# A change to a kernel

A Trainium2 kernel in Tile for eight cores. Each change is traced through the code before it is run; then its result is given, and at the end why.

## The inputs

From the reference program:

~~~python
D_MODEL = 1024
BATCH = 1
SEQ = 256
DEPTH = 2
GRID_W = 64
CTX_LEN = 256
EPS = 1e-6
ROPE_THETA = 10000.0
Q_BLOCK = 128
N_MOD = 6
CHUNK = 128
A_GROUPS = 4
A_WIDTH = 512
A_HEAD = A_WIDTH // A_GROUPS
B_WIDTH = 512
POOL_WINDOWS = (2, 4, 8, 16)
B_GROUP = B_WIDTH // len(POOL_WINDOWS)
AB_IN = 2 * A_WIDTH + B_WIDTH
AB_OUT = A_WIDTH + B_WIDTH
HEAD_DIM = 64
C_HEADS = 8
C_KV_HEADS = 2
C_Q = C_HEADS * HEAD_DIM
C_KV = C_KV_HEADS * HEAD_DIM
D_HEADS = 8
D_NOPE = 64
D_ROPE = 32
D_V = 64
Q_RANK = 384
KV_RANK = 256
OFF_KC = C_Q
OFF_VC = OFF_KC + C_KV
OFF_CQ = OFF_VC + C_KV
OFF_CKV = OFF_CQ + Q_RANK
OFF_KR = OFF_CKV + KV_RANK
CD_IN = OFF_KR + D_ROPE
CD_OUT = C_HEADS * HEAD_DIM + D_HEADS * D_V
D_FF = 2816
N_EXPERTS = 8
TOP_K = 2
D_FF_EXPERT = 2816
kernel_name = "hybrid_diffusion_prefix_trunk"
_drawn_inputs = setup_float32
def setup_float32(seed: int = 0) -> dict:
    key = jax.random.key(0)
    ks = iter(jax.random.split(key, 32))
    n_even = (DEPTH + 1) // 2
    n_odd = DEPTH // 2
    D = D_MODEL
    def nrm(shape, scale):
        return scale * jax.random.normal(next(ks), shape, jnp.float32)
    def gain(shape):
        return 1.0 + 0.1 * jax.random.normal(next(ks), shape, jnp.float32)
    return {
        "x": nrm((BATCH, SEQ, D), 1.0),
        "c": nrm((BATCH, D), 1.0),
        "ctx": nrm((BATCH, CTX_LEN, D), 1.0),
        "c_ctx": nrm((D,), 1.0),
        "ada_w": nrm((DEPTH, D, N_MOD * D), D ** -0.5),
        "ada_b": nrm((DEPTH, N_MOD * D), 0.02),
        "ab_w_in": nrm((n_even, D, AB_IN), D ** -0.5),
        "a_v_gain": gain((n_even, A_WIDTH)),
        "a_w_s": nrm((n_even, A_GROUPS, CHUNK, CHUNK), CHUNK ** -0.5),
        "a_b_s": gain((n_even, A_GROUPS, CHUNK)),
        "b_w_pool": nrm((n_even, len(POOL_WINDOWS), B_GROUP, B_GROUP), B_GROUP ** -0.5),
        "b_scale": gain((n_even, B_WIDTH)),
        "ab_w_out": nrm((n_even, AB_OUT, D), AB_OUT ** -0.5),
        "ffn_w_gate": nrm((n_even, D, D_FF), D ** -0.5),
        "ffn_w_up": nrm((n_even, D, D_FF), D ** -0.5),
        "ffn_w_down": nrm((n_even, D_FF, D), D_FF ** -0.5),
        "cd_w_in": nrm((n_odd, D, CD_IN), D ** -0.5),
        "c_q_gain": gain((n_odd, HEAD_DIM)),
        "c_k_gain": gain((n_odd, HEAD_DIM)),
        "d_cq_gain": gain((n_odd, Q_RANK)),
        "d_ckv_gain": gain((n_odd, KV_RANK)),
        "d_w_uq": nrm((n_odd, Q_RANK, D_HEADS * (D_NOPE + D_ROPE)), Q_RANK ** -0.5),
        "d_w_ukv": nrm((n_odd, KV_RANK, D_HEADS * (D_NOPE + D_V)), KV_RANK ** -0.5),
        "cd_w_out": nrm((n_odd, CD_OUT, D), CD_OUT ** -0.5),
        "moe_router": nrm((n_odd, D, N_EXPERTS), D ** -0.5),
        "moe_w_gate": nrm((n_odd, N_EXPERTS, D, D_FF_EXPERT), D ** -0.5),
        "moe_w_up": nrm((n_odd, N_EXPERTS, D, D_FF_EXPERT), D ** -0.5),
        "moe_w_down": nrm((n_odd, N_EXPERTS, D_FF_EXPERT, D), D_FF_EXPERT ** -0.5),
        "final_gain": gain((D,)),
    }
def setup_float32(seed=0):
    import zlib
    import numpy as np
    out = dict(_drawn_inputs(seed))
    spreads = {}
    factors = {'c_q_gain': 8.0, 'c_k_gain': 7.016, 'd_cq_gain': 3.794}
    for name, (base, spread) in spreads.items():
        noise = np.random.default_rng([zlib.crc32(name.encode()), seed]).standard_normal(out[name].shape)
        drawn = base * np.exp(spread * noise) if base else spread * noise
        out[name] = __import__('jax').numpy.asarray(drawn.astype(out[name].dtype))
    for name, factor in factors.items():
        out[name] = (out[name] * factor).astype(out[name].dtype)
    return out
def setup_inputs():
    return {k: jnp.asarray(v).astype(jnp.bfloat16) for k, v in setup_float32(0).items()}
~~~

## The kernel

This version passes the check below. Parts that the changes do not touch are left out, as marked.

~~~python
import numpy as np
import concourse.bass as bass
from concourse import mybir
BF = mybir.dt.bfloat16
F32 = mybir.dt.float32
H = mybir.dt.float16
I32 = mybir.dt.int32
ACT = mybir.ActivationFunctionType
OP = mybir.AluOpType
AX = mybir.AxisListType
G = [list(range(8))]
A8 = ("core_a", "core_b", "hbm")
EPS = 1e-6
NE = 8
FS = 352
MT = [(0, 128), (128, 128), (256, 96)]
MX = [0, 128, 224]
def input_shard_spec():
    return {
        "ada_w": (None, None, A8),
        "ada_b": (None, A8),
        "a_w_s": (None, None, ("core_b", "hbm"), None),
# ... lines 23 to 45 left out
def _rope(rot):
    ax = rot // 2
    t = np.arange(256)
    inv = 10000.0 ** (-np.arange(0, ax, 2, dtype=np.float32) / ax)
    ang = np.concatenate([(t // 64)[:, None] * inv, (t % 64)[:, None] * inv], -1).astype(np.float32)
    return np.cos(ang), np.sin(ang)
# ... lines 52 to 64 left out
def kernel(tc, ins, outs):
    nc = tc.nc
    V, S, T, P = nc.vector, nc.scalar, nc.tensor, nc.gpsimd
# ... lines 68 to 72 left out
    def sbpool(name, **kw):
        p = tc.sbuf_pool(name=name, bufs=1, **kw)
        es.append(p)
        return p.__enter__()
# ... lines 77 to 79 left out
    def phase(name):
        if cur[0] is not pers:
            es.pop().__exit__(None, None, None)
        cur[0] = sbpool(name, reuse_waits="tile") if name else pers
    psp = tc.psum_pool(name="ps", bufs=8)
    pp = psp.__enter__()
    def bank(dt=F32):
        return pp.tile([128, 512 if dt == F32 else 1024], dt, name="bank", tag="bank")
    PERS = set("cm zero iota1 iotaf eps dum xc s16a s16b vrow rtb gqk rtr ident triu onesD ones1 ct cth sil silf vec mine0 mine1 mt0 mt1 mods0 mods1 "
               "sc1_0 sc2_0 sc1_1 sc2_1 xT tmp sq hN rb h2 h1 rtf hb hm lg top nv0 ex".split())
    nrs = [0]
    def table(f, src=None):
        return S.activation(dum[:], eps[0:1, 0:1] if src is None else src, f, bias=eps[0:1, 0:1], scale=0.0)
    def rsq(dst, src, after=None):
        nrs[0] += 1
        t = at(list(dst.shape), F32, f"rsq{nrs[0]}")
        i = S.activation(t[:], src, ACT.Sqrt, bias=eps[0:dst.shape[0], 0:1])
        if after is not None:
            tc.add_manual_dep(i.ins, after.ins.name, NOSYNC, reason="table order")
        V.reciprocal(dst, t[:])
    def wt(shape, off, name, dt=BF):
        return wp.tile(shape, dt, name=name, tag=name, offset=off)
    def at(shape, dt, name, **kw):
        return (pers if name in PERS else cur[0]).tile(shape, dt, name=name, tag=name, **kw)
# ... lines 104 to 111 left out
    NOSYNC = mybir.DependencyInfo(mybir.DependencyClass.NoSync, mybir.DependencyReason.DATA)
    SYNC = mybir.DependencyInfo(mybir.DependencyClass.Sync, mybir.DependencyReason.DATA)
    gate = [None]
    depth = [2]
    def ldw(out, in_):
        i = ld(out=out, in_=in_)
        if gate[0] is not None:
            tc.add_manual_dep(i.ins, gate[0].ins.name, SYNC, reason="bulk load behind the exchange")
        if len(bulk) >= depth[0]:
            tc.add_manual_dep(i.ins, bulk[-depth[0]].ins.name, SYNC, reason="bulk load depth")
        bulk.append(i)
    def lds(out, in_):
        i = ld(out=out, in_=in_)
        tc.add_manual_dep(i.ins, bulk[-1].ins.name, NOSYNC, reason="small load behind the bulk load")
    xd, cd_ = ins["x"], ins["ctx"]
    vrow = at([96, 128], BF, "vrow")
    def lds2(out, in_):
        lds(out, in_)
    la = nc.scalar.dma_start
    GU = 11328
    DN = 6144
# ... lines 133 to 143 left out
    def kp(src):
        return src.rearrange("(k p) n -> p k n", p=128)
# ... lines 146 to 150 left out
    def rows(p):
        return nc.s_assert_within(32 * p - 8 + 8 * ((7 - p) // 7) - 8 * (p // 7), 0, 208), nc.s_assert_within(128 * (p // 4), 0, 128)
    def own(p):
        return nc.s_assert_within(8 - 8 * ((7 - p) // 7) + 8 * (p // 7), 0, 16)
    def vload(a, b, src, q=nc.sync.dma_start):
        q(out=vrow[a:b, :], in_=src.rearrange("(k p) -> k p", p=128))
# ... lines 157 to 165 left out
    for q, p, src, tt in chunks:
        q(out=tt[:], in_=src[0, bass.ds(rows(p)[1], 128), :])
    ldw(out=w_ada0[:, 4:8, :], in_=kp(ada[0, 512:1024, :]))
    for v, (q, p, src, tt) in enumerate(chunks):
        q(out=th[48 * v:48 * v + 48, :], in_=src[0, bass.ds(rows(p)[0], 48), :])
    win = ins["ab_w_in"]
    def ld_in(i):
        for h in range(2):
            ldw(out=w_in[i][:, 4 * h:4 * h + 4, :], in_=kp(win[0, 512 * h:512 * h + 512, 512 * i:512 * i + 512]))
    w_gu = [wt([128, 16 * FS], e * GU, f"w_gu{e}") for e in range(NE)]
    w_dn = [wt([128, 3, 1024], 8 * GU + e * DN, f"w_dn{e}") for e in range(NE)]
    def ld_down(dst, src):
        ldw(out=dst[:, 0:2, :], in_=src[0:256, :].rearrange("(m p) n -> p m n", p=128))
        ldw(out=dst[0:96, 2, :], in_=src[256:352, :])
    def ld_gu(es_, parts=(0, 1)):
        for e in es_:
            for a in parts:
                nm = ("moe_w_gate", "moe_w_up")[a]
                ldw(out=w_gu[e][:, 8 * FS * a:8 * FS * a + 8 * FS].rearrange("p (k n) -> p k n", k=8), in_=kp(ins[nm][0, e]))
    ld_in(1)
    idh = cm[:, 0:128]
    ident = at([128, 128], BF, "ident")
    V.tensor_copy(ident[:], cm[:, 0:128])
    triu = at([128, 128], BF, "triu")
    onesD = at([128, 128], BF, "onesD")
    V.memset(onesD[:], 1.0 / 1024)
    zero = at([128, 128], BF, "zero")
    V.memset(zero[:], 0.0)
    ones1 = at([128, 128], BF, "ones1")
    V.memset(ones1[:], 1.0)
    iota1 = at([128, 256], BF, "iota1")
    P.iota(iota1[:], [[1, 256]], base=1, channel_multiplier=0, allow_small_or_imprecise_dtypes=True)
    iotaf = at([128, 512], H, "iotaf")
    P.iota(iotaf[:], [[1, 512]], base=1, channel_multiplier=0, allow_small_or_imprecise_dtypes=True)
    vt_ps = bank(BF)
    T.transpose(vt_ps[:, 0:16], vrow[0:16, :], ident[0:16, 0:16])
# ... lines 202 to 205 left out
    table(ACT.Sqrt, cth[0:1, 0:1])
    V.tensor_scalar(cth[:], cth[:], 0.5, 0.5, OP.mult, OP.add)
    V.tensor_mul(ct[:], ct[:], cth[:])
    sil = at([128, 8, 4], BF, "sil")
# ... lines 210 to 219 left out
    def warm(n, after, bk_=None):
        ps = bank() if bk_ is None else bk_
        for i in range(n):
            m_ = T.matmul(ps[:], zero[:], iotaf[:], start=True, stop=True)
            tc.add_manual_dep(m_.ins, after.ins.name, SYNC, reason="clock keep-alive")
    mis = []
    def ada_mods(l, w):
        ps = bank()
        pv = ps[:, 0:24].rearrange("p (i v) -> p i v", v=4)
        T.matmul(ps[:, 0:24], zero[:], iotaf[:, 0:24], start=True, stop=False, skip_group_check=True)
        for k in range(8):
            for i in range(6):
                T.matmul(pv[:, i, :], w[:, k, 128 * i:128 * i + 128], sil[:, k, :], start=False, stop=(k == 7), skip_group_check=True)
        m = at([128, 6, 2], F32, f"mine{l}")
        t = at([128, 6, 2], F32, f"mt{l}")
        vb = vec[:, 16 + 6 * l:22 + 6 * l].unsqueeze(2).to_broadcast([128, 6, 2])
        V.tensor_add(t[:], pv[:, :, 2:4], vb)
        mi = V.tensor_add(m[:], pv[:, :, 0:2], t[:])
# ... lines 238 to 240 left out
        M = every[:].rearrange("p r (i v) -> p (r i) v", v=2)
# ... lines 242 to 246 left out
    def xchg(out, in_, src=None, **kw):
        with tc.collective(replica_groups=G, shared_outs=[out], sems=1) as cc:
            (recv,) = cc.sems
            inc = cc.remote_dma_broadcast_einops(out, in_, remote_sem=recv, **kw)
            gate[0] = src or cc.last_trigger
            cc.wait_inc(recv, inc, acquire=[out])
    def xchg2(outs_, ins_, src=None, **kw):
        with tc.collective(replica_groups=G, shared_outs=[o[:] for o in outs_], sems=2) as cc:
            incs = [cc.remote_dma_broadcast_einops(o[:], i, remote_sem=r, **kw) for o, i, r in zip(outs_, ins_, cc.sems)]
            gate[0] = src or cc.last_trigger
            for o, r, n in zip(outs_, cc.sems, incs):
                cc.wait_inc(r, n, acquire=[o[:]])
    def gather(out, in_, pat, src=None, **kw):
        xchg(out, in_, src, repeat=pat, **kw)
    def a2a(out, in_, src=None, pat="R p S f -> S p R f"):
        xchg(out, in_, src, rearrange=pat)
# ... lines 263 to 266 left out
    def msq(i):
        t, n = tiles[i]
        return S.activation(junk[0:n, :], t[0:n, :], ACT.Square, scale=1.0 / 32, accum_out=ms[0:n, i:i + 1])
# ... lines 270 to 280 left out
    pt = at([96, 4, 64], H, "pt")
    lds(pt[:], c_pool[bass.ds(pid, 1), :, :, :].rearrange("a p g t -> (a p) g t"))
    bsb = at([128, 4, 32], BF, "bsb")
    lds(bsb[:], ins["a_b_s"][0:1].flatten().partition_broadcast(128).rearrange("a (g p) -> a g p", g=4))
# ... lines 285 to 294 left out
    def token_t(i):
# ... lines 296 to 298 left out
        tc.add_manual_dep(ti.ins, mis[0].ins.name, NOSYNC, reason="modulation vectors first")
        pst = bank(H)
        pv = pst[:].rearrange("p (k t) -> p k t", k=8)
        for k in range(8):
            T.transpose(pv[:, k, 0:n], tn[0:n, 128 * k:128 * k + 128], idh[0:n, 0:n])
        if i:
            S.copy(out=hCH[i][:], in_=pv[:, :, 0:n])
        else:
            V.tensor_copy(hCH[i][:], pv[:, :, 0:n])
# ... lines 308 to 318 left out
    V.tensor_copy(xT[:].rearrange("p k (v t) -> p k v t", v=2),
                  pv[:, :, 0:96].rearrange("p k (v t) -> p k v t", v=2)[:, :, :, bass.ds(own(nc.vector.partition_id()), 32)])
    hH = hCH[2][:].rearrange("p k (v t) -> p k v t", v=2)
    def mod1(ap, k, v, eng):
        sc, sh = m0["sc1"][:, k, v:v + 1], m0["sh1"][:, k, v:v + 1]
        if eng == 2:
            P.tensor_scalar(ap, ap, sc, sh, OP.mult, OP.add)
        elif eng:
            S.activation(ap, ap, ACT.Identity, bias=sh, scale=sc)
        else:
            V.tensor_scalar(ap, ap, sc, sh, OP.mult, OP.add)
    for v in range(2):
        for k in range(8):
# ... lines 332 to 346 left out
    for g in range(4):
        for k in range(8):
            T.matmul(pu[:, g, :], w_in[0][:, k, 128 * g:128 * g + 128], hH[:, k, :, bass.ds(oT_, 32)], start=(k == 0), stop=(k == 7), skip_group_check=True)
    ug = at([128, 4, 64], F32, "ug")
    ugi = S.activation(ug[:], pu, ACT.Gelu)
# ... lines 352 to 364 left out
    zb = at([96, 512], H, "zb")
    S.copy(out=zb[:], in_=psz[0:96, :])
    cat = at([128, 8, 64], H, "cat")
    psp_ = bank()
    ppv = psp_[:, 0:256].rearrange("p (g t) -> p g t", g=4)
    for g in range(4):
        T.matmul(ppv[:, g, :], zb[:, 128 * g:128 * g + 128], pt[:, g, :], start=True, stop=True, skip_group_check=True)
    pool_t = at([128, 4, 64], H, "pool_t")
    S.copy(out=pool_t[:], in_=ppv)
    wsv = at([128, 2, 4, 32], H, "wsv")
    for v in range(2):
# ... lines 376 to 378 left out
    for g in range(4):
        for v in range(2):
            T.matmul(psv[:, g, v, :], vg[v][:, 128 * g:128 * g + 128], wsv[:, v, g, :], start=True, stop=True, skip_group_check=True)
    sb = at([128, 4, 2, 32], F32, "sb")
    for g in range(4):
        V.scalar_tensor_tensor(sb[:, g], psv[:, g], vgain[:, g:g + 1], bsb[:, g, :].unsqueeze(1).to_broadcast([128, 2, 32]), OP.mult, OP.add)
    V.tensor_mul(cat[:, 0:4, :], sb[:].rearrange("p g v t -> p g (v t)"), ug[:])
    psy = bank()
    pyv = psy[:, 0:256].rearrange("p (g t) -> p g t", g=4)
    for g in range(4):
        T.matmul(pyv[:, g, :], wpl[:, g, :], pool_t[:, g, :], start=True, stop=True, skip_group_check=True)
    V.tensor_mul(cat[:, 4:8, :], pyv, bscale.unsqueeze(2).to_broadcast([128, 4, 64]))
    tmp = at([128, 8, 64], F32, "tmp")
    def vb(a):
        return a.unsqueeze(3).to_broadcast([128, 8, 2, 32])
    def v4(a):
        return a.rearrange("p k (v t) -> p k v t", v=2)
# ... lines 396 to 400 left out
    def resid(pss_, g, n=64, sc=None, st=None, np_=4, out=None, sh=None, wm=(0, 0)):
        st = bank() if st is None else st
        w = 8 // np_
        def bc(a, q):
            if n == 64:
                return a[:, q, :].unsqueeze(3).to_broadcast([128, q.stop - q.start, 2, 32])
            return a[:, q, 0:1].to_broadcast([128, q.stop - q.start, 32])
        def v4(a, q):
            return a[:, q, 0:n].rearrange("p k (v t) -> p k v t", v=2) if n == 64 else a[:, q, 0:n]
# ... lines 410 to 422 left out
        for h in (0, 4):
            q = slice(h, h + 4)
            last[0] = V.tensor_mul(hN[:, q, 0:n], xc[:, q, 0:n], rb[:, 0:n].unsqueeze(1).to_broadcast([128, 4, n]))
            if sh is not None:
                last[0] = V.tensor_add(v4(hN if out is None else out, q), v4(hN, q), bc(sh, q))
    pm2 = [bank(), bank()]
    for b_ in pm2:
        T.matmul(b_[:, 0:256], zero[:], iotaf[:, 0:256], start=True, stop=False, skip_group_check=True)
    for kh in (0, 4):
        for j in range(8):
            for k in range(kh, kh + 4):
                T.matmul(pm2[j // 4][:, 64 * (j % 4):64 * (j % 4) + 64], w_out[:, k, 128 * j:128 * j + 128], cat[:, k, :], start=False, stop=(k == 7), skip_group_check=True)
    h2 = at([128, 8, 64], H, "h2")
    resid(pm2, m0["g1"], 64, m0["sc2"], out=h2, sh=m0["sh2"], wm=(0, 9))
    table(ACT.Silu, rb[0:1, 0:1])
    warm(4, last[0])
    phase("ph_ffn")
# ... lines 440 to 449 left out
    rtb = at([64, 192], F32, "rtb")
    lds(rtb[:], c_rope[bass.ds(pid, 1), :, :].rearrange("a p t -> (a p) t"))
    gqk = at([64, 4, 64], BF, "gqk")
    for i, nm in enumerate(("c_q_gain", "c_k_gain")):
        g = ins[nm][0:1, :].flatten().partition_broadcast(64)
        lds(gqk[:, 2 * i, :], g)
        lds(gqk[:, 2 * i + 1, 0:32], g[:, 32:64])
# ... lines 457 to 462 left out
    for m, (o, n) in enumerate(MT):
        pg, pu_ = bank(), bank()
        for w, ps in ((w_fg, pg), (w_fu, pu_)):
            for k in range(8):
                T.matmul(ps[0:n, :], w[:, k, o:o + n], H2v[k // 4][:, :, k % 4, :], start=(k == 0), stop=(k == 7))
        S.activation(sg[0:n, :], pg[0:n, :], ACT.Silu)
        V.tensor_mul(fact[0:n, m, :], sg[0:n, :], pu_[0:n, :])
    table(ACT.Sqrt, fact[0:1, 2, 0:1])
# ... lines 471 to 474 left out
    for hf in range(2):
        for j in range(4 * hf, 4 * hf + 4):
# ... lines 477 to 480 left out
            if j % 2:
                pi = S.copy(out=part[hf][:, :, j % 4, :], in_=src)
            else:
                V.tensor_copy(part[hf][:, :, j % 4, :], src)
# ... lines 485 to 489 left out
    for hf in range(2):
        ps = bank()
        for r in range(8):
            T.matmul(ps[:, 0:256], idh, fr[hf][:, r, :], start=(r == 0), stop=(r == 7))
        psf.append(ps)
        if hf == 0:
# ... lines 496 to 498 left out
    for h0, hn, gi in ((0, 8, 0), (8, 2, 2)):
        for z in range(2):
            P.tensor_mul(tabs[:, z, h0:h0 + hn, :], rtb[:, 64 * z:64 * z + 64].unsqueeze(1).to_broadcast([64, hn, 64]),
                         gqk[:, gi + z, :].unsqueeze(1).to_broadcast([64, hn, 64]))
    vr3 = bank(BF)
    T.transpose(vr3[:, 0:13], vrow[64:77, :], ident[64:77, 64:77])
# ... lines 505 to 509 left out
    tc.add_manual_dep(ci.ins, last[0].ins.name, NOSYNC, reason="late load")
# ... lines 511 to 527 left out
    S.activation(cn[:, 384:640], zA[:, 0:256], ACT.Copy, scale=st1[:, 11:12])
    S.copy(out=krs[:], in_=zA[:, 256:288])
    zn = at([64, 10, 64], H, "zn")
    sqr = at([64, 10, 64], H, "sqr")
    qi = [None]
    def qk_norm(z, a, b):
        qi[0] = S.activation(sqz[:, a:b, :], z, ACT.Square, scale=0.125)
        V.tensor_reduce(st1[:, a:b], sqz[:, a:b], AX.X, OP.add)
        rsq(st1[:, a:b], st1[:, a:b])
        V.tensor_mul(zn[:, a:b], z, st1[:, a:b].unsqueeze(2).to_broadcast([64, b - a, 64]))
        V.tensor_mul(sqr[:, a:b, 0:32], zn[:, a:b, 32:64], tabs[:, 1, a:b, 0:32])
        V.tensor_mul(sqr[:, a:b, 32:64], zn[:, a:b, 0:32], tabs[:, 1, a:b, 32:64])
        V.tensor_mul(zn[:, a:b], zn[:, a:b], tabs[:, 0, a:b])
    qk_norm(zC[:, 0:128].rearrange("p (h d) -> p h d", d=64), 8, 10)
    P.tensor_add(pk[:, :, 64:128].rearrange("p (a b) d -> p a b d", a=2), zn[:, 8:10].unsqueeze(2).to_broadcast([64, 2, 4, 64]),
                 sqr[:, 8:10].unsqueeze(2).to_broadcast([64, 2, 4, 64]))
    pst = bank(H)
    pv = pst[:].rearrange("p (k t) -> p k t", k=16)
    for k in range(5):
        T.transpose(pv[:, k, :], cn[:, 128 * k:128 * k + 128], idh[0:64, 0:64])
    for k in range(4, 8):
        T.matmul(zD, h1[:, k, :], w_cd[:, k, 0:512], start=False, stop=(k == 7))
    cnT = at([128, 5, 64], H, "cnT")
    V.tensor_mul(cnT[:], pv[:, 0:5, :], vec[:, 48:53].unsqueeze(2).to_broadcast([128, 5, 64]))
    qd = []
    for a in range(2):
# ... lines 554 to 566 left out
    P.tensor_mul(krr[:, 1, :], krs[:], rtb[:, 128:160])
    P.tensor_add(pk[:, :, 352:384], krr[:, 0:1, :].to_broadcast([64, 8, 32]), krr[:, 1:2, :].to_broadcast([64, 8, 32]))
    qk_norm(zD.rearrange("p (h d) -> p h d", d=64), 0, 8)
    ai = V.tensor_add(pk[:, :, 0:64], zn[:, 0:8], sqr[:, 0:8])
    ci = S.copy(out=pk[:, :, 128:192].rearrange("p (a b) d -> p a b d", a=2),
           in_=zC[:, 128:256].rearrange("p (a d) -> p a d", a=2).unsqueeze(2).to_broadcast([64, 2, 4, 64]))
    tc.add_manual_dep(ci.ins, qi[0].ins.name, NOSYNC, reason="norms first")
    qr = at([64, 8, 2, 32], F32, "qr")
    qs = at([64, 8, 32], F32, "qs")
    def rt(a, b):
        return rtb[:, a:b].unsqueeze(1).to_broadcast([64, 8, b - a])
    for a in range(2):
        q4 = slice(4 * a, 4 * a + 4)
        S.copy(out=qs[:, q4], in_=qd[a][:, :, 64:96])
        S.copy(out=pk[:, q4, 192:256], in_=qd[a][:, :, 0:64])
    P.tensor_mul(qr[:, :, 0, 0:16], qs[:, :, 16:32], rt(160, 176))
    P.tensor_mul(qr[:, :, 0, 16:32], qs[:, :, 0:16], rt(176, 192))
    P.tensor_mul(qr[:, :, 1, :], qs[:], rt(128, 160))
    ri_ = V.tensor_add(pk[:, :, 256:288], qr[:, :, 0, :], qr[:, :, 1, :])
    tc.add_manual_dep(ri_.ins, ai.ins.name, NOSYNC, reason="last on the path")
    for a in range(2):
        q4 = slice(4 * a, 4 * a + 4)
        S.copy(out=pk[:, q4, 384:448], in_=kvp[a][:, :, 64:128])
        pi = S.copy(out=pk[:, q4, 288:352], in_=kvp[a][:, :, 0:64])
    rk = at([64, 8, 448], H, "rk")
    ti = table(ACT.Exp, pk[0:1, 7, 288:289])
# ... lines 593 to 601 left out
    for r in range(8):
        T.transpose(pq[:, 64 * r:64 * r + 64], rk[:, r, 0:128], idh[0:64, 0:64])
    qT = [at([64, 256], H, "qT0"), at([96, 256], H, "qT1")]
    kT = [at([64, 512], H, "kT0"), at([96, 512], H, "kT1")]
    V.tensor_copy(qT[0][:].rearrange("p (r t) -> p r t", r=8), pq[0:64, 0:512].rearrange("p (r t) -> p r t", r=8)[:, :, 0:32])
    S.copy(out=kT[0][:], in_=pq[64:128, 0:512])
    pq, pk_ = bank(H), bank(H)
    for r in range(8):
        T.transpose(pq[0:96, 32 * r:32 * r + 32], rk[0:32, r, 192:288], idh[0:32, 0:32])
    for r in range(8):
        T.transpose(pk_[0:96, 64 * r:64 * r + 64], rk[:, r, 288:384], idh[0:64, 0:64])
    V.tensor_copy(qT[1][:], pq[0:96, 0:256])
    S.copy(out=kT[1][:], in_=pk_[0:96, 0:512])
    oT = at([128, 8, 32], H, "oT")
    mx = at([128, 4], F32, "mx")
# ... lines 617 to 621 left out
    def score(c):
        i, b = c // 2, c % 2
        sc = (64, 96)[i] ** -0.5
        ps = bank()
        T.matmul(ps[:], qT[i][:, 128 * b:128 * b + 128], kT[i][:], start=True, stop=True)
        scs.append(ps)
        r_ = V.tensor_reduce(mx[:, c:c + 1], ps[:], AX.X, OP.max)
        if prev[0] is not None:
            tc.add_manual_dep(r_.ins, prev[0].ins.name, NOSYNC, reason="softmax order")
        m_ = prev[0] = V.tensor_scalar_mul(mx[:, c:c + 1], mx[:, c:c + 1], -sc)
        e_ = S.activation(pr[c][:], ps[:], ACT.Exp, bias=mx[:, c:c + 1], scale=sc, accum_out=sm[:, c:c + 1])
        return e_, m_
# ... lines 634 to 638 left out
    for c in range(4):
# ... lines 640 to 643 left out
        for r in range(4):
            T.transpose(pt_[:, 128 * r:128 * r + 128], pr[c][:, 128 * r:128 * r + 128], idh)
        if b:
            S.copy(out=prT[c][:].rearrange("p r q -> p (r q)"), in_=pt_[:, 0:512])
        else:
            V.tensor_copy(prT[c][:].rearrange("p r q -> p (r q)"), pt_[:, 0:512])
        for r in range(4):
            T.matmul(pso[64 * i:64 * i + 64, 128 * b:128 * b + 128], v2[:, r, 64 * i:64 * i + 64], prT[c][:, r, :], start=(r == 0), stop=(r == 3), skip_group_check=True)
        if b:
            oi = V.tensor_copy(oT[64 * i:64 * i + 64].rearrange("p r t -> p (r t)"), pso[64 * i:64 * i + 64, 0:256])
# ... lines 654 to 659 left out
    for j in range(8):
        for r in range(8):
            T.matmul(pm2[j // 4][:, 32 * (j % 4):32 * (j % 4) + 32], w_co[:, r, 128 * j:128 * j + 128], ro[:, r, :], start=(r == 0), stop=(r == 7), skip_group_check=True)
    resid(pm2, m1["g1"], 32, m1["sc2"], sh=m1["sh2"])
    table(ACT.Exp, rb[0:1, 0:1])
    psl = bank()
    for k in range(8):
        T.matmul(psl[0:32, 0:8], hN[:, k, 0:32], rtf[:, k, :], start=(k == 0), stop=(k == 7))
    hb = at([128, 8, 32], H, "hb")
    S.copy(out=hb[:], in_=hN[:, :, 0:32])
    pst = bank(H)
    for k in range(8):
        T.transpose(pst[0:32, 128 * k:128 * k + 128], hb[:, k, :], idh)
    hm = at([32, 1032], H, "hm")
    S.copy(out=hm[:, 0:512], in_=pst[0:32, 0:512])
    S.copy(out=hm[:, 512:1024], in_=pst[0:32, 512:1024])
    lg = at([32, 8], F32, "lg")
    V.tensor_copy(lg[:], psl[0:32, 0:8])
    top = at([32, 8], F32, "top")
    V.max(top[:], lg[:])
    nv0 = at([32, 2], F32, "nv0")
    V.tensor_scalar_mul(nv0[:, 0:1], top[:, 0:1], -1.0)
    ex = at([32, 8], F32, "ex")
    S.activation(ex[:], lg[:], ACT.Exp, bias=nv0[:, 0:1])
    V.scalar_tensor_tensor(lg[:], lg[:], top[:, 1:2], ex[:], OP.is_ge, OP.mult)
    V.tensor_reduce(nv0[:, 1:2], lg[:], AX.X, OP.add)
    V.reciprocal(nv0[:, 1:2], nv0[:, 1:2])
    hi = V.tensor_scalar_mul(hm[:, 1024:1032], lg[:], nv0[:, 1:2])
    table(ACT.Silu, hm[0:1, 1024:1025])
    phase("ph_moe")
    hall = at([128, 2, 1032], H, "hall")
    gather(hall[:], hm[:], "R (p b) f -> S (R p) b f", sizes={"b": 2}, src=hi)
    depth[0] = 4
    def ld_dn(e):
        src = ins["moe_w_down"][0, e]
        ldw(out=w_dn[e][:, 0:2, :], in_=src[0:256, :].rearrange("(m p) n -> p m n", p=128))
        ldw(out=w_dn[e][:, 2, :], in_=src[224:352, :])
    for e in range(2):
        ld_dn(e)
    ld_gu([6])
    for e in range(2, 4):
        ld_dn(e)
    ld_gu([7])
    for e in range(4, 8):
        ld_dn(e)
    psp.__exit__(None, None, None)
    with tc.psum_pool(name="mps", bufs=1) as mp:
        bk = [mp.tile([128, 512], F32, name=f"bk{i}", tag=f"bk{i}") for i in range(8)]
        def half(i):
            return bk[i][:].rearrange("p (a n) -> p a n", a=2)
        for i in (2, 3):
            V.memset(bk[i][:], 0.0)
        for i in (4, 5, 6, 7):
            T.matmul(bk[i][:], zero[:], iotaf[:], start=True, stop=True)
        mk = at([128, 2, 8], BF, "mk")
        V.tensor_scalar(mk[:], hall[:, :, 1024:1032], 0.0, None, OP.is_gt)
        rkp = bk[0][:, 0:24].rearrange("p (a e) -> p a e", a=3)
        T.matmul(rkp[:, 2, :], ones1[:], mk[:, 0, :], start=True, stop=False, skip_group_check=True)
        T.matmul(rkp[:, 2, :], ones1[:], mk[:, 1, :], start=False, stop=True, skip_group_check=True)
        T.matmul(rkp[:, 0, :], triu[:], mk[:, 0, :], start=True, stop=True, skip_group_check=True)
        T.matmul(rkp[:, 1, :], ones1[:], mk[:, 0, :], start=True, stop=False, skip_group_check=True)
        T.matmul(rkp[:, 1, :], triu[:], mk[:, 1, :], start=False, stop=True, skip_group_check=True)
        ri = at([1, 16], I32, "ri")
        V.tensor_scalar(ri[:, 0:8], rkp[0:1, 2, :], 1.0, 256.0, OP.max, OP.min)
        r1 = at([128, 2, 8], F32, "r1")
        V.scalar_tensor_tensor(r1[:], rkp[:, 0:2, :], 1.0, mk[:], OP.add, OP.mult)
        cnt = at([128, 8], F32, "cnt")
        cnti = V.tensor_copy(cnt[:], rkp[:, 2, :])
        smt = at([128, 4, 256], H, "smt")
        yc = [at([128, 2, 768], H, f"yc{i}") for i in range(4)]
        sub = tc.sbuf_pool(name="sub1", bufs=1, reuse_waits="tile")
        cur[0] = sub.__enter__()
        pe_t = [at([128, 2, 256], BF, f"pe{e}") for e in range(4)]
        def onehot(e):
            for b in range(2):
                V.tensor_scalar(pe_t[e % 4][:, b, :], iota1[:], r1[:, b, e:e + 1], None, OP.is_equal)
        onehot(0)
        gt = at([128, 2, 8], F32, "gt")
        mkf = at([128, 2, 8], F32, "mkf")
        cum = at([128, 9], F32, "cum")
        V.memset(cum[:, 0:1], 0.0)
        one8 = at([128, 8], F32, "one8")
        V.memset(one8[:], 1.0)
        V.tensor_tensor_scan(cum[:, 1:9], one8[:], cnt[:], 0.0, OP.mult, OP.add)
        V.tensor_scalar_min(ri[:, 8:16], cum[0:1, 0:8], 512.0)
        onehot(1)
        why = "the counts are clamped to 1..256 and the starts to 0..512 just before the load"
        def vals(eng, a, b, hi):
            return nc.values_load_multi_w_load_instructions(ri[0:1, a:b], engines=[eng], min_val=1 if a == 0 else 0, max_val=hi,
                                                            skip_runtime_bounds_check_because=why)[1]
        ET = mybir.EngineType
        regs = {}
        for nm, eng, et in (("pe", T, ET.PE), ("act", S, ET.Activation), ("dve", V, ET.DVE)):
            ns = vals(et, 0, 8, 256)
            for h in (0, 4):
                pat = [[(1, v)] if nm == "pe" else [(1, v), (256, 2)] for v in ns[h:h + 4]]
                for z in range(0, 4, 4 if nm == "pe" else 2):
                    w = 4 if nm == "pe" else 2
                    eng.move_shape([eng.shape_register(h + z + q) for q in range(w)], pat[z:z + w])
            regs[nm] = [eng.shape_register(q) for q in range(8)]
        ost = vals(ET.DVE, 8, 16, 512) + vals(ET.Activation, 8, 16, 512)
        hg = [at([128, 8, 256], BF, f"hg{i}") for i in range(2)]
        fa = at([128, NE, 3, 256], BF, "fa")
        def gather_mm(e, j):
            pb = half(j % 2)
            for a in range(2):
                k = 2 * j + a
                for b in range(2):
                    T.matmul(pb[:, a, :].shape_from_register(regs["pe"][e]), hall[:, b, 128 * k:128 * k + 128],
                             pe_t[e % 4][:, b, :].shape_from_register(regs["pe"][e]), start=(b == 0), stop=(b == 1), skip_group_check=True)
            dst = hg[e % 2][:, 2 * j:2 * j + 2, :]
            if j % 2 == 0:
                S.activation(dst.shape_from_register(regs["act"][e]), pb.shape_from_register(regs["act"][e]), ACT.Copy)
            else:
                V.tensor_scalar(dst.shape_from_register(regs["dve"][e]), pb.shape_from_register(regs["dve"][e]), 1.0, None, OP.mult)
        sgm = [at([128, 256], F32, f"sgm{i}") for i in range(2)]
        def gu_mm(e, m):
            o = MX[m]
            pb = half(4 + m)
            for a in range(2):
                for k in range(8):
                    T.matmul(pb[:, a, :].shape_from_register(regs["pe"][e]), w_gu[e][:, (8 * a + k) * FS + o:(8 * a + k) * FS + o + 128],
                             hg[e % 2][:, k, :].shape_from_register(regs["pe"][e]), start=(k == 0), stop=(k == 7), skip_group_check=True)
            s_ = sgm[m % 2]
            S.activation(s_[:], pb[:, 0, :], ACT.Silu)
            V.tensor_mul(fa[:, e, m, :], s_[:], pb[:, 1, :])
            if m == 2:
                V.memset(fa[0:32, e, 2, :], 0.0)
        nd = [0]
        def down_mm(e, i):
            pb = half((2, 3, 7)[nd[0] % 3])
            nd[0] += 1
            for a in range(2):
                j = 2 * i + a
                for m in range(3):
                    T.matmul(pb[:, a, :].shape_from_register(regs["pe"][e]), w_dn[e][:, m, 128 * j:128 * j + 128],
                             fa[:, e, m, :].shape_from_register(regs["pe"][e]), start=(m == 0), stop=(m == 2), skip_group_check=True)
            dst = yc[i][:, :, bass.ds(ost[8 * (i % 2) + e], 256)]
            if i % 2:
                S.copy(out=dst, in_=pb)
            else:
                V.tensor_copy(dst, pb)
        cp = at([128, 2, 8], F32, "cp")
        chi = at([128, 2, 4], F32, "chi")
        scm = at([128, 2, 512], H, "scm")
        scl = at([128, 512], H, "scl")
        for j in range(4):
            gather_mm(0, j)
        P.tensor_copy(gt[:], hall[:, :, 1024:1032])
        P.tensor_copy(mkf[:], mk[:])
        P.tensor_tensor(cp[:], r1[:], cum[:, 0:8].unsqueeze(1).to_broadcast([128, 2, 8]), OP.add)
        P.tensor_mul(cp[:], cp[:], mkf[:])
        for e in range(NE):
            if e + 2 < NE:
                onehot(e + 2)
            if e == 1:
                V.tensor_reduce(chi[:, :, 0:1], cp[:], AX.X, OP.max)
                V.tensor_reduce(chi[:, :, 1:2], cp[:], AX.X, OP.add)
                V.tensor_reduce(chi[:, :, 3:4], gt[:], AX.X, OP.add)
                P.tensor_sub(chi[:, :, 1:2], chi[:, :, 1:2], chi[:, :, 0:1])
                V.tensor_tensor(cp[:], cp[:], chi[:, :, 0:1].to_broadcast([128, 2, 8]), OP.is_equal)
                P.tensor_mul(cp[:], cp[:], gt[:])
            if e == 2:
                V.tensor_reduce(chi[:, :, 2:3], cp[:], AX.X, OP.add)
                P.tensor_sub(chi[:, :, 3:4], chi[:, :, 3:4], chi[:, :, 2:3])
                for b in range(2):
                    P.tensor_scalar(scm[:, b, :], iotaf[:], chi[:, b, 0:1], chi[:, b, 2:3], OP.is_equal, OP.mult)
                    P.tensor_scalar(scl[:], iotaf[:], chi[:, b, 1:2], chi[:, b, 3:4], OP.is_equal, OP.mult)
                    P.tensor_add(scm[:, b, :], scm[:, b, :], scl[:])
            more = e + 1 < NE
            gu_mm(e, 0)
            if more:
                gather_mm(e + 1, 0)
                gather_mm(e + 1, 1)
            gu_mm(e, 1)
            if e:
                down_mm(e - 1, 0)
                down_mm(e - 1, 1)
            gu_mm(e, 2)
            if more:
                gather_mm(e + 1, 2)
                gather_mm(e + 1, 3)
            if e:
                down_mm(e - 1, 2)
                down_mm(e - 1, 3)
            if e == NE - 1:
                b7 = bk[0][:].bitcast(H).rearrange("p (s t) -> p s t", s=4)
                for s in range(4):
                    for b in range(2):
                        T.transpose(b7[:, s, 128 * b:128 * b + 128], scm[:, b, 128 * s:128 * s + 128], idh)
                S.copy(out=smt[:], in_=b7)
        ys = [wt([128, 4, 512], 2 * GU + 4096 * h, f"ys{h}", H) for h in range(2)]
        part2 = [wt([128, 8, 4, 32], 2 * GU + 8192 + 2048 * h, f"part2{h}", H) for h in range(2)]
        yr = [wt([128, 8, 128], 4 * GU + 2048 * h, f"yr{h}", H) for h in range(2)]
        def slots(hf, s, bi):
            pb = bk[bi][:].bitcast(H)[:, 512 * (s % 2):512 * (s % 2) + 512]
            for j in range(4):
                T.transpose(pb[:, 128 * j:128 * j + 128], yc[2 * hf + j // 2][:, j % 2, 128 * s:128 * s + 128], idh)
            if s % 2:
                S.copy(out=ys[hf][:, s, :], in_=pb)
            else:
                V.tensor_copy(ys[hf][:, s, :], pb)
        def scat(hf, j):
            return bk[(4, 5, 6, 1)[j]][:, 256 * hf:256 * hf + 256]
        def scatter(hf, ss):
            for j in range(4):
                for s in ss:
                    T.matmul(scat(hf, j), ys[hf][:, s, 128 * j:128 * j + 128], smt[:, s, :], start=False, stop=(s == 3), skip_group_check=True)
        for j in range(4):
            T.matmul(bk[(4, 5, 6, 1)[j]][:], zero[:], iotaf[:], start=True, stop=False, skip_group_check=True)
        for hf in range(2):
            slots(hf, 0, 0)
            slots(hf, 1, 0)
        for i in range(4):
            down_mm(NE - 1, i)
        for hf in range(2):
            scatter(hf, (0, 1))
        for hf in range(2):
            slots(hf, 2, (2, 7)[hf])
            slots(hf, 3, (2, 7)[hf])
            scatter(hf, (2, 3))
            for j in range(4):
                src = scat(hf, j).rearrange("p (b s t) -> p s t b", b=2, s=8)
                dst = part2[hf][:, :, j, :].rearrange("p s (t b) -> p s t b", b=2)
                if j % 2:
                    S.copy(out=dst, in_=src)
                else:
                    pi = V.tensor_copy(dst, src)
        xchg2(yr, [p[:].rearrange("p s j t -> p s (j t)") for p in part2], rearrange="R p S f -> S p R f")
        warm(5, pi, bk[3])
        for hf in range(2):
            for r in range(8):
                T.matmul(bk[(0, 2)[hf]][:, 0:128], idh, yr[hf][:, r, :], start=(r == 0), stop=(r == 7))
        table(ACT.Sqrt, part2[1][0:1, 0, 3, 0:1])
        resid([bk[0], bk[2]], m1["g2"], 32, fgain.unsqueeze(2), bk[7], np_=2)
        hmo = [at([32, 512], BF, f"hmo{h}") for h in range(2)]
        oall = [wt([32, 8, 512], 8192 * h, f"oall{h}") for h in range(2)]
        for hf in range(2):
            pb = bk[3 + hf][:]
            S.copy(out=hb[:, 4 * hf:4 * hf + 4, :], in_=hN[:, 4 * hf:4 * hf + 4, 0:32])
            pb = pb.bitcast(H)
            for k in range(4):
                T.transpose(pb[0:32, 128 * k:128 * k + 128], hb[:, 4 * hf + k, :], idh)
            if hf:
                V.tensor_copy(hmo[hf][:], pb[0:32, 0:512])
            else:
                S.copy(out=hmo[hf][:], in_=pb[0:32, 0:512])
        xchg2(oall, [h[:] for h in hmo], repeat="R p f -> S p R f")
        for hf, q in enumerate((nc.sync, nc.scalar)):
            q.dma_start(out=outs[0][0, :, 512 * hf:512 * hf + 512].rearrange("(r p) f -> p r f", r=8), in_=oall[hf][:])
        sub.__exit__(None, None, None)
    for p in reversed(es):
        p.__exit__(None, None, None)
~~~

## The check

Each version is built for the chip and then run in the instruction-level simulator with its race detector on. The run must end, and the outputs must be finite and agree with the reference within bounds. A version can fail by a data race, a semaphore race, a deadlock, NaN or inf, wrong values, a read of memory that it has not written, or a refusal by the build. The simulator fills memory that was never written with NaN and refuses most reads of bytes that still belong to an earlier tile. Tile gives a tile its slot at its first write; tiles of one tag take their slots in the order in which the code first writes them, while other ready work may be reordered; a deadlock over slots is found when the kernel is built.

## Change 1, to the kernel above

~~~diff
--- before.py
+++ after.py
@@ -730,9 +730,12 @@
         sub = tc.sbuf_pool(name="sub1", bufs=1, reuse_waits="tile")
         cur[0] = sub.__enter__()
         pe_t = [at([128, 2, 256], BF, f"pe{e}") for e in range(4)]
+        mul = [None]
         def onehot(e):
             for b in range(2):
-                V.tensor_scalar(pe_t[e % 4][:, b, :], iota1[:], r1[:, b, e:e + 1], None, OP.is_equal)
+                i = V.tensor_scalar(pe_t[e % 4][:, b, :], iota1[:], r1[:, b, e:e + 1], None, OP.is_equal)
+                if mul[0] is not None:
+                    tc.add_manual_dep(i.ins, mul[0].ins.name, NOSYNC, reason="after the product")
         onehot(0)
         gt = at([128, 2, 8], F32, "gt")
         mkf = at([128, 2, 8], F32, "mkf")
@@ -757,6 +760,10 @@
                     w = 4 if nm == "pe" else 2
                     eng.move_shape([eng.shape_register(h + z + q) for q in range(w)], pat[z:z + w])
             regs[nm] = [eng.shape_register(q) for q in range(8)]
+            if nm == "act":
+                for h in (0, 4):
+                    eng.move_shape([eng.shape_register(8 + h + q) for q in range(4)], [[(1, v)] for v in ns[h:h + 4]])
+                regs["act1"] = [eng.shape_register(8 + q) for q in range(8)]
         ost = vals(ET.DVE, 8, 16, 512) + vals(ET.Activation, 8, 16, 512)
         hg = [at([128, 8, 256], BF, f"hg{i}") for i in range(2)]
         fa = at([128, NE, 3, 256], BF, "fa")
@@ -768,7 +775,7 @@
                     T.matmul(pb[:, a, :].shape_from_register(regs["pe"][e]), hall[:, b, 128 * k:128 * k + 128],
                              pe_t[e % 4][:, b, :].shape_from_register(regs["pe"][e]), start=(b == 0), stop=(b == 1), skip_group_check=True)
             dst = hg[e % 2][:, 2 * j:2 * j + 2, :]
-            if j % 2 == 0:
+            if j < 3:
                 S.activation(dst.shape_from_register(regs["act"][e]), pb.shape_from_register(regs["act"][e]), ACT.Copy)
             else:
                 V.tensor_scalar(dst.shape_from_register(regs["dve"][e]), pb.shape_from_register(regs["dve"][e]), 1.0, None, OP.mult)
@@ -781,10 +788,10 @@
                     T.matmul(pb[:, a, :].shape_from_register(regs["pe"][e]), w_gu[e][:, (8 * a + k) * FS + o:(8 * a + k) * FS + o + 128],
                              hg[e % 2][:, k, :].shape_from_register(regs["pe"][e]), start=(k == 0), stop=(k == 7), skip_group_check=True)
             s_ = sgm[m % 2]
-            S.activation(s_[:], pb[:, 0, :], ACT.Silu)
-            V.tensor_mul(fa[:, e, m, :], s_[:], pb[:, 1, :])
+            S.activation(s_[:].shape_from_register(regs["act1"][e]), pb[:, 0, :].shape_from_register(regs["act1"][e]), ACT.Silu)
+            mul[0] = V.tensor_mul(fa[:, e, m, :], s_[:], pb[:, 1, :])
             if m == 2:
-                V.memset(fa[0:32, e, 2, :], 0.0)
+                P.memset(fa[0:32, e, 2, :], 0.0)
         nd = [0]
         def down_mm(e, i):
             pb = half((2, 3, 7)[nd[0] % 3])
@@ -794,8 +801,8 @@
                 for m in range(3):
                     T.matmul(pb[:, a, :].shape_from_register(regs["pe"][e]), w_dn[e][:, m, 128 * j:128 * j + 128],
                              fa[:, e, m, :].shape_from_register(regs["pe"][e]), start=(m == 0), stop=(m == 2), skip_group_check=True)
-            dst = yc[i][:, :, bass.ds(ost[8 * (i % 2) + e], 256)]
-            if i % 2:
+            dst = yc[i][:, :, bass.ds(ost[8 * (i > 0) + e], 256)]
+            if i:
                 S.copy(out=dst, in_=pb)
             else:
                 V.tensor_copy(dst, pb)
@@ -809,45 +816,53 @@
         P.tensor_copy(mkf[:], mk[:])
         P.tensor_tensor(cp[:], r1[:], cum[:, 0:8].unsqueeze(1).to_broadcast([128, 2, 8]), OP.add)
         P.tensor_mul(cp[:], cp[:], mkf[:])
-        for e in range(NE):
-            if e + 2 < NE:
-                onehot(e + 2)
+        def scatter_matrix(e):
+            def after(i):
+                tc.add_manual_dep(i.ins, mul[0].ins.name, NOSYNC, reason="after the product")
             if e == 1:
-                V.tensor_reduce(chi[:, :, 0:1], cp[:], AX.X, OP.max)
-                V.tensor_reduce(chi[:, :, 1:2], cp[:], AX.X, OP.add)
-                V.tensor_reduce(chi[:, :, 3:4], gt[:], AX.X, OP.add)
+                after(V.tensor_reduce(chi[:, :, 0:1], cp[:], AX.X, OP.max))
+                after(V.tensor_reduce(chi[:, :, 1:2], cp[:], AX.X, OP.add))
+                after(V.tensor_reduce(chi[:, :, 3:4], gt[:], AX.X, OP.add))
                 P.tensor_sub(chi[:, :, 1:2], chi[:, :, 1:2], chi[:, :, 0:1])
-                V.tensor_tensor(cp[:], cp[:], chi[:, :, 0:1].to_broadcast([128, 2, 8]), OP.is_equal)
+                after(V.tensor_tensor(cp[:], cp[:], chi[:, :, 0:1].to_broadcast([128, 2, 8]), OP.is_equal))
                 P.tensor_mul(cp[:], cp[:], gt[:])
             if e == 2:
-                V.tensor_reduce(chi[:, :, 2:3], cp[:], AX.X, OP.add)
+                after(V.tensor_reduce(chi[:, :, 2:3], cp[:], AX.X, OP.add))
                 P.tensor_sub(chi[:, :, 3:4], chi[:, :, 3:4], chi[:, :, 2:3])
-                for b in range(2):
-                    P.tensor_scalar(scm[:, b, :], iotaf[:], chi[:, b, 0:1], chi[:, b, 2:3], OP.is_equal, OP.mult)
-                    P.tensor_scalar(scl[:], iotaf[:], chi[:, b, 1:2], chi[:, b, 3:4], OP.is_equal, OP.mult)
-                    P.tensor_add(scm[:, b, :], scm[:, b, :], scl[:])
+            b = (e - 2) % 2
+            if e in (2, 3):
+                P.tensor_scalar(scm[:, b, :], iotaf[:], chi[:, b, 0:1], chi[:, b, 2:3], OP.is_equal, OP.mult)
+            if e in (4, 5):
+                P.tensor_scalar(scl[:], iotaf[:], chi[:, b, 1:2], chi[:, b, 3:4], OP.is_equal, OP.mult)
+                P.tensor_add(scm[:, b, :], scm[:, b, :], scl[:])
+        for e in range(NE):
             more = e + 1 < NE
-            gu_mm(e, 0)
+            gu_mm(e, 2)
+            if e == NE - 1:
+                b7 = bk[0][:].bitcast(H).rearrange("p (s t) -> p s t", s=4)
+                for s in range(4):
+                    for b in range(2):
+                        T.transpose(b7[:, s, 128 * b:128 * b + 128], scm[:, b, 128 * s:128 * s + 128], idh)
+                S.copy(out=smt[:, 0:2], in_=b7[:, 0:2])
+                V.tensor_copy(smt[:, 2:4], b7[:, 2:4])
+            if e >= 1:
+                scatter_matrix(e)
             if more:
                 gather_mm(e + 1, 0)
                 gather_mm(e + 1, 1)
-            gu_mm(e, 1)
+            gu_mm(e, 0)
             if e:
                 down_mm(e - 1, 0)
                 down_mm(e - 1, 1)
-            gu_mm(e, 2)
+            gu_mm(e, 1)
+            if e + 2 < NE:
+                onehot(e + 2)
             if more:
                 gather_mm(e + 1, 2)
                 gather_mm(e + 1, 3)
             if e:
                 down_mm(e - 1, 2)
                 down_mm(e - 1, 3)
-            if e == NE - 1:
-                b7 = bk[0][:].bitcast(H).rearrange("p (s t) -> p s t", s=4)
-                for s in range(4):
-                    for b in range(2):
-                        T.transpose(b7[:, s, 128 * b:128 * b + 128], scm[:, b, 128 * s:128 * s + 128], idh)
-                S.copy(out=smt[:], in_=b7)
         ys = [wt([128, 4, 512], 2 * GU + 4096 * h, f"ys{h}", H) for h in range(2)]
         part2 = [wt([128, 8, 4, 32], 2 * GU + 8192 + 2048 * h, f"part2{h}", H) for h in range(2)]
         yr = [wt([128, 8, 128], 4 * GU + 2048 * h, f"yr{h}", H) for h in range(2)]
@@ -865,13 +880,13 @@
             for j in range(4):
                 for s in ss:
                     T.matmul(scat(hf, j), ys[hf][:, s, 128 * j:128 * j + 128], smt[:, s, :], start=False, stop=(s == 3), skip_group_check=True)
-        for j in range(4):
-            T.matmul(bk[(4, 5, 6, 1)[j]][:], zero[:], iotaf[:], start=True, stop=False, skip_group_check=True)
         for hf in range(2):
             slots(hf, 0, 0)
             slots(hf, 1, 0)
         for i in range(4):
             down_mm(NE - 1, i)
+        for j in range(4):
+            T.matmul(bk[(4, 5, 6, 1)[j]][:], zero[:], iotaf[:], start=True, stop=False, skip_group_check=True)
         for hf in range(2):
             scatter(hf, (0, 1))
         for hf in range(2):
~~~

### Trace

1. The diff, hunk by hunk.
 - `mul = [None]`; `onehot` gets a NoSync edge from `mul[0]`. Touches `pe_t`, VectorE order.
 - ACT shape registers 8..15 are loaded with `[(1, v)]` and named `regs["act1"]`.
 - `gather_mm`: j = 0, 1, 2 evacuate on ScalarE, j = 3 on VectorE. Banks 0 and 1, `hg`.
 - `gu_mm`: Silu takes `act1` shapes on both operands; the product keeps whole operands and is stored in `mul[0]`; the `fa` memset moves to GpSimd. Banks 4, 5, 6, `sgm`, `fa`.
 - `down_mm`: i = 0 on VectorE, i = 1, 2, 3 on ScalarE, with `ost[8 * (i > 0) + e]`.
 - The combine-matrix work becomes `scatter_matrix(e)`, spread over e = 1..5; `gu_mm` order becomes 2, 0, 1; `onehot(e + 2)` moves later; the `smt` transposes move up and their copy is split.
 - The zeroing matmuls of banks 4, 5, 6, 1 move behind the last `down_mm`.

2. `onehot` and its edges. `onehot(0)` and `onehot(1)` run with `mul[0]` None. At e = 0, `onehot(2)` comes after `gu_mm(0, 1)` and depends on the product of m = 1. At e = 1, `gather_mm(2, 0)` reads `pe_t[2]`, already written. At e = 5, `onehot(7)` writes `pe_t[3]`, last read by `gather_mm(3, ...)` at e = 2; `gather_mm(7, 0)` follows at e = 6. Every edge points from an earlier VectorE instruction to a later one, so no cycle arises.

3. Shape registers. The PE loop already makes four-wide calls with one-dimensional patterns; ACT now does so at 8..11 and 12..15. `ns` is still ACT's own list there. Do 16 shape registers exist on ACT? The Trainium skill does not say, and no printed line bounds the index. This stays an unknown of the builder and carries no finding.

4. `gather_mm`. For e = 0: j = 0 uses bank 0 (ACT), j = 1 bank 1 (ACT), j = 2 bank 0 (ACT), j = 3 bank 1 (VectorE). `regs["act"]` holds `[(1, v), (256, 2)]`, which fits both `dst` (k stride 256) and `pb` (half stride 256). The matmul that reuses bank 0 is a tracked write after read. `hg` columns below v are written for all k = 0..7, and `gu_mm` reads `hg` through the PE register with the same v. This place closes.

5. `gu_mm`, operand by operand, for the first trip e = 0, m = 2. Let v be the count of expert 0, loaded from `ri[0:1, 0:8]` and clamped to 1..256.
 - Matmuls write columns 0..v-1 of both halves of bank 6.
 - `S.activation(s_[:].shape_from_register(regs["act1"][e]), ...)` writes columns 0..v-1 of `sgm[0]`.
 - `mul[0] = V.tensor_mul(fa[:, e, m, :], s_[:], pb[:, 1, :])` reads columns 0..255 of `sgm[0]` and of the bank's second half.
 Who writes columns v..255 of each source?

6. The PSUM source first. `for i in (4, 5, 6, 7): T.matmul(bk[i][:], zero[:], iotaf[:], start=True, stop=True)` writes all 512 columns of bank 6, so `pb[:, 1, v:256]` holds zeros. That half closes.

7. The SBUF source next. `sgm = [at([128, 256], F32, f"sgm{i}") for i in range(2)]` creates the tiles in `sub1`, with no memset after it. In the old code the first toucher was `S.activation(s_[:], pb[:, 0, :], ACT.Silu)`, all 256 columns. In the new code the only writer stops at v. Under the names `sgm0` and `sgm1` no other printed line writes, and `at` for a name outside `PERS` gives a tile of `cur[0]`, here the fresh `sub1`. Nothing writes columns v..255 before the first read.

8. Can v be 256, which would close the gap? `V.scalar_tensor_tensor(lg[:], lg[:], top[:, 1:2], ex[:], OP.is_ge, OP.mult)` keeps two experts per token. With 256 tokens that makes 512 choices over 8 experts, a mean of 64 (ties aside). For expert 0 to fill the tile, every token would have to choose it; with random router weights this is not plausible. Later trips widen the written prefix of `sgm[0]` only to the largest count so far, still well under 256. `sgm[1]`, first written at e = 0, m = 1, has the same gap.

9. Does the gap reach an output? `down_mm` reads `fa[:, e, m, :].shape_from_register(regs["pe"][e])`, only columns below v, so the bad columns of `fa` go no further. The values downstream would be clean. The read itself still happens: `tensor_mul` consumes columns v..255 of `sgm[0]`. The checker fills unwritten memory with NaN and refuses bytes still belonging to an earlier tile. `sub1` opens after several phases of pools have closed, so its bytes may have served other tiles; either way the read is of bytes that `sgm0` never received. It is the same on every schedule.

10. The memset on GpSimd. `P.memset(fa[0:32, e, 2, :], 0.0)` is an SBUF write, legal there. It overlaps the product's output, so Tile orders it after the product, and the later `down_mm` matmul waits for it. Closes.

11. `down_mm`. `ost` is eight DVE values then eight ACT values; i = 0 takes `ost[e]`, i = 1, 2, 3 take `ost[8 + e]`, each matching its engine. For a given `yc[i]` all experts write on one engine, in order, so the surplus columns of expert e are overwritten by e + 1 as before. Sources are banks 2, 3, 7, memset or zeroed in full.

12. `scatter_matrix`. e = 1 forms `chi` 0, 1, 3 and masks `cp`; e = 2 forms `chi` 2 and finishes 3. With `b = (e - 2) % 2`, e = 2 and 3 write `scm` for b = 0, 1; e = 4 and 5 build `scl` and add it for b = 0, 1. `scm` is complete before the e = 7 transposes. `mul[0]` is set by then, so `after` is valid.

13. Bank 0 at e = 7. Its last gather use is `gather_mm(7, 2)` at e = 6, ahead of the transposes. `S.copy(out=smt[:, 0:2], ...)` and `V.tensor_copy(smt[:, 2:4], ...)` read one bank from two engines. By the Trainium skill's PSUM page that pair collides if simultaneous, but Tile serializes same-bank pairs of two engines within a tensor. `slots(0, 0, 0)` then waits for both reads. Closes.

14. The moved zeroing. `slots(..., 0)` uses bank 0 and `down_mm(7, i)` uses banks 2, 3, 7; neither touches 4, 5, 6, 1. The four matmuls still precede `scatter(hf, (0, 1))`, whose matmuls use `start=False` and add onto zeros. Closes.

15. Weighing. One fault is certain on every schedule: at e = 0, m = 2 the product reads all 256 columns of `sgm[0]` after Silu wrote only v. An unknown shape register limit would come earlier, at build, but no line supports it. The same fault could be reported as NaN on the way, since the unwritten bytes hold NaN if no earlier tile owned them. The forecast is a read of unwritten or stale bytes at the first expert's product.

Verdict before the run: it reads memory that it has not written, or goes out of bounds (chance of passing: 7 in 100).

### Result

The version read memory that it had not written, or went out of bounds.

~~~text
concourse.bass_interp.WorkerFailure: Worker process crashed during simulation: 1 (exit code 1), 2 (exit code 1), 3 (exit code 1), 4 (exit code 1), 5 (exit code 1), 6 (exit code 1), 7 (exit code 1), 8 (exit code 1)
Worker 1 raised RuntimeError: Attempt to read data for sbuf tensor sgm0_1723 (id: 175) accessed memory that's partially uninitialized
(The other workers' errors are in this exception's `raised`, and on stderr.)
~~~

## Trying a fix

Step 7 found this fault: the tensor `sgm0` of the message is `sgm[0]`, and "partially uninitialized" is its columns from the count v to 255, which the whole-width product reads at e = 0, m = 2. A repair must fill both `sgm` tiles before the first Silu.

~~~diff
--- before.py
+++ after.py
@@ -781,4 +781,6 @@
                 V.tensor_scalar(dst.shape_from_register(regs["dve"][e]), pb.shape_from_register(regs["dve"][e]), 1.0, None, OP.mult)
         sgm = [at([128, 256], F32, f"sgm{i}") for i in range(2)]
+        for s_ in sgm:
+            V.memset(s_[:], 0.0)
         def gu_mm(e, m):
             o = MX[m]
~~~

The two memsets write all 256 columns of `sgm0` and `sgm1`, and Tile orders each Silu behind them, so every product reads written bytes; the surplus of `fa` stays unread. No tile is added, so space is unchanged. The first write in `sub1` may come earlier, but it waits for older tiles there. What remains is a fault later in the expert loop or the combine, such as the split `smt` copy, which the crash hid. Chance of passing: 90 in 100.

The patched version passed the check.

The pass confirms that the two memsets remove the refused read and that no second fault stops this run; it was not run on a chip. The patch cures the read by supplying the missing write, adds one order, each tile's first Silu behind its memset, and gives up no part of the change. "A repair must fill both `sgm` tiles before the first Silu" is too strong: columns v to 255 need a value only before the product, or the product could be narrowed by the same count. The code shows no other place to mend: `hg` is read by the count that wrote it.

## Why change 1 failed

The rule that decides the case is the checker's: every byte that a VectorE product reads must be written before it is read, needed by the result or not. Before the change the Silu wrote `s_[:]` whole, which protected the product.

On a chip the outputs would be unharmed (not run). The product is elementwise along the free dimension, so leftover bytes stay in the columns that no result uses.

The trace in hindsight. The real cause was reached. Steps 5 and 7 decided it, and step 9 is right that the bad columns stop before the outputs. Step 8 rested on an estimate, "not plausible" for a count of 256; the message's "partially uninitialized" settles it for the failing read. Step 3's doubt about ACT shape registers 8 to 15 is settled for the build and the simulator, since the patched version still uses them and passed. Step 9 left open unwritten or stale bytes, and step 15 NaN; the message reports uninitialized memory. The patched version's pass showed no second fault.

To carry over. When a write is narrowed to a runtime shape, check that each later reader of that tile reads no more than that count, or that some other write covers the remaining columns it reads before it reads them.
